# A change to a kernel

A Trainium2 kernel in Tile. Each change is traced through the code before it is run; then its result is given, and at the end why.

## The inputs

From the reference program:

~~~python
D_MODEL = 1024
BATCH = 1
SEQ = 256
DEPTH = 1
HEAD_DIM = 64
BRANCH_WIDTH = D_MODEL // 2
N_BRANCHES = 4
N_HEADS = BRANCH_WIDTH // HEAD_DIM
SSM_HEADS = N_HEADS
SSM_GROUPS = 2
SSM_STATE = 128
SSM_CONV = 4
SSM_CHUNK = 256
SSM_BC = SSM_GROUPS * SSM_STATE
SSM_CONV_DIM = BRANCH_WIDTH + 2 * SSM_BC
MOBA_BLOCK = 256
MOBA_TOPK = 3
MOBA_Q_CHUNK = 64
FOX_Q_BLOCK = 128
SWA_WINDOW = 128
SWA_KV_HEADS = 2
REL_BUCKETS = 32
REL_MAX_EXACT = REL_BUCKETS // 2
REL_MAX_DISTANCE = 1024
N_BIAS_HEADS = 2 * N_HEADS
D_FF = 256 * math.ceil(8 * D_MODEL / 3 / 256)
NORM_EPS = 1e-6
SPLIT_SIZES = (
    BRANCH_WIDTH,
    SSM_CONV_DIM,
    SSM_HEADS,
    3 * BRANCH_WIDTH,
    3 * BRANCH_WIDTH,
    N_HEADS,
    BRANCH_WIDTH,
    2 * SWA_KV_HEADS * HEAD_DIM,
    N_BRANCHES * D_MODEL,
)
D_IN_PROJ = sum(SPLIT_SIZES)
SPLIT_POINTS = [int(v) for v in np.cumsum(SPLIT_SIZES)[:-1]]
DEPTH_2 = 2
N_MIXERS = 2
HG_HEADS = 8
HG_DK = D_MODEL // HG_HEADS
HG_CHUNK = 64
def setup_inputs(seed=0):
    out = dict(first_inputs(seed))
    for name, value in second_inputs(seed + 1).items():
        if name != "x":
            out[name + "_2"] = value
    return out
def setup_inputs(seed=0):
    import zlib
    import numpy as np
    out = dict(_drawn_inputs(seed))
    spreads = {}
    factors = {'conv_b': 3.041,
     'sinks': 2.7,
     'norm_mix_2': 2.747,
     'norm_ffn_2': 3.103,
     'norm_final_2': 8.113,
     'hgrn_lb_2': 7.265,
     'hgrn_norm_2': 4.163,
     'lru_conv_b_2': 8.106,
     'lru_ba_2': 64.0,
     'lru_bx_2': 60.647}
    for name, (base, spread) in spreads.items():
        noise = np.random.default_rng([zlib.crc32(name.encode()), seed]).standard_normal(out[name].shape)
        drawn = base * np.exp(spread * noise) if base else spread * noise
        out[name] = jnp.asarray(drawn.astype(out[name].dtype))
    for name, factor in factors.items():
        out[name] = (out[name] * factor).astype(out[name].dtype)
    return out
~~~

## The kernel

This version passes the check below. Parts that the changes do not touch are left out, as marked.

~~~python
from contextlib import ExitStack
import numpy as np
import concourse.bass as bass
import concourse.tile as tile
from concourse import mybir
from concourse.masks import make_identity
F32 = mybir.dt.float32
F32R = mybir.dt.float32r
I32 = mybir.dt.int32
AF = mybir.ActivationFunctionType
ALU = mybir.AluOpType
AX = mybir.AxisListType
P = 128
D = 1024
S = 256
FF = 2816
EPS = 1e-6
NEG = -1.0e30
NV = 383
BUCKET_START = list(range(17)) + [21, 27, 35, 46, 59, 77, 99, 128, 166, 216]
def bucket_onehot():
    m = np.zeros((33, 2, NV), np.float32)
    for v in range(NV):
        d = 255 - v
        b = sum(1 for s in BUCKET_START if s <= max(d, 0)) - 1
        for g, lim in enumerate((256, 128)):
            if 0 <= d < lim:
                m[b, g, v] = 1.0
            else:
                m[32, g, v] = 1.0
    return m
COLS = [("norm_mix", 8), ("norm_ffn", 8), ("norm_final", 8), ("norm_mix_2", 16), ("norm_ffn_2", 16), ("conv_w", 32),
# ... lines 33 to 59 left out
class Build:
    def __init__(self, tc, a):
        self.tc, self.nc, self.a = tc, tc.nc, a
        self.uid = 0
        self.turn = 0
        self.share = 0
        self.parts = 2
    def nm(self, s):
        self.uid += 1
        return f"{s}_{self.uid}"
    def acc(self):
        return self.ps_acc.tile([P, 512], F32, tag="acc", name=self.nm("acc"))
    def tp(self):
        return self.ps_tp.tile([P, 512], F32, tag="tp", name=self.nm("tp"))
    def split(self, hi, lo, src, eng=None):
        self.nc.scalar.copy(hi, src)
        (eng or self.nc.vector).tensor_tensor(lo, src, hi.bitcast(F32), op=ALU.subtract)
    def split_scaled(self, hi, lo, src, col):
        self.nc.scalar.activation(hi, src, AF.Copy, scale=col)
        self.nc.vector.scalar_tensor_tensor(lo, src, col, hi.bitcast(F32), op0=ALU.mult, op1=ALU.subtract)
    def weights(self, dmas, nk, ncols):
        nc = self.nc
        raw = self.wraw.tile([P, 2048], F32, tag="raw", name=self.nm("raw"))
# ... lines 83 to 85 left out
        step = max(1, min(nk, 1024 // ncols))
        for k0 in range(0, nk, step):
            n = min(step, nk - k0)
            hi = self.wspl.tile([P, 1024], F32R, tag="whi", name=self.nm("whi"))
            lo = self.wspl.tile([P, 1024], F32R, tag="wlo", name=self.nm("wlo"))
# ... lines 91 to 95 left out
    def split_engine(self):
        self.turn += 1
        return self.nc.gpsimd if self.share and self.turn % self.share == 0 else self.nc.vector
    def wunit(self, w, k0, nk, c0, ncols):
        src = w[k0 * P:(k0 + nk) * P, c0:c0 + ncols].rearrange("(k p) c -> p k c", p=P)
        n = self.parts
        self.parts = 1
        def load(r3):
            for i in range(n):
                ks = slice(i * nk // n, (i + 1) * nk // n)
                self.nc.sync.dma_start(r3[:, ks], src[:, ks])
        return self.weights(load, nk, ncols)
    def mm3(self, ps, sh, sl, mh, ml, start, stop):
        mm = self.nc.tensor.matmul
        mm(ps, sh, mh, start=start, stop=False)
        mm(ps, sh, ml, start=False, stop=False)
        mm(ps, sl, mh, start=False, stop=stop)
    def gemm_a(self, hk, w, chunks, apart=0):
        K = len(hk)
        ps = [[self.acc() for _ in range(2)] for _ in chunks]
        nk = 2048 // max(c[1] for c in chunks)
        nk = 8 if nk >= 8 else 4
        late = []
        for k0 in range(0, K, nk):
            n = min(nk, K - k0)
            for ci, (c0, ncols) in enumerate(chunks):
                wk = self.wunit(w, k0, n, c0, ncols)
                for t in range(2):
                    for k in range(n):
                        if t and k0 >= K - apart:
                            late.append((ci, k0 + k, ncols, wk[k]))
                        else:
                            self.mm_a(ps[ci][t], t, hk, k0 + k, ncols, wk[k])
        for ci, k, ncols, wk in late:
            self.mm_a(ps[ci][1], 1, hk, k, ncols, wk)
        return ps
    def mm_a(self, ps, t, hk, k, ncols, wk):
        ts = slice(t * P, (t + 1) * P)
        h, l = hk[k]
        self.mm3(ps[:, :ncols], h[:, ts], l[:, ts], *wk, k == 0, k == len(hk) - 1)
    def gemm_b(self, hk, w, c0, nblk):
        wk = self.wunit(w, 0, 8, c0, nblk * P)
        return [self.block_b(hk, wk, slice(b * P, (b + 1) * P)) for b in range(nblk)]
    def block_b(self, hk, wk, cs):
        n, m = len(hk), cs.stop - cs.start
        ps = self.acc()[:m, :S]
        for k in range(n):
            self.mm3(ps, wk[k][0][:, cs], wk[k][1][:, cs], hk[k][0], hk[k][1], k == 0, k == n - 1)
        return ps
    def norm_input(self, x, n, t, wcol, hi, lo, ss):
        nc = self.nc
        xc = x[:, t, n * 512:(n + 1) * 512]
        junk = self.tmp.tile([P, 512], F32, tag="junk", name=self.nm("junk"), bufs=1)
        if ss is not None:
            nc.scalar.activation(junk, xc, AF.Square, accum_out=ss[:, t, n:n + 1])
        ps = self.tp()
        for j in range(4):
            nc.tensor.transpose(ps[:, j * P:(j + 1) * P], xc[:, j * P:(j + 1) * P], self.ident)
        tsc = self.tmp.tile([P, 4, P], F32, tag="tsc", name=self.nm("tsc"))
        nc.vector.tensor_tensor(tsc, ps.rearrange("p (k c) -> p k c", k=4),
                                wcol[:, n * 4:(n + 1) * 4].unsqueeze(2).to_broadcast([P, 4, P]), op=ALU.mult)
        sl = slice(t * P, (t + 1) * P)
        self.split(hi[n][:, :, sl], lo[n][:, :, sl], tsc)
    def new_h(self):
        hi = [self.hp.tile([P, 4, S], F32R, tag=f"hh{n}", name=self.nm("hh")) for n in range(2)]
        lo = [self.hp.tile([P, 4, S], F32R, tag=f"hl{n}", name=self.nm("hl")) for n in range(2)]
        hk = [(hi[n][:, j], lo[n][:, j]) for n in range(2) for j in range(4)]
        return hi, lo, hk
    def stat(self):
        return self.small.tile([P, 2, 2], F32, tag="ss", name=self.nm("ss"))
    def rstd(self, ss, scale=1.0 / D):
        nc = self.nc
        r = self.small.tile([P, 2], F32, tag="rstd", name=self.nm("rstd"))
        nc.vector.tensor_tensor(r, ss[:, :, 0], ss[:, :, 1], op=ALU.add)
        self.rsqrt(r, r, scale)
        return r
    def rsqrt(self, out, sumsq, scale):
        nc = self.nc
        nc.vector.tensor_scalar(out, sumsq, scale, EPS, op0=ALU.mult, op1=ALU.add)
        self.invsqrt(out)
    def invsqrt(self, v):
        self.nc.gpsimd.tensor_tensor(v, v, self.mhalf.to_broadcast(list(v.shape)), op=ALU.pow)
    def row(self, r):
        made = []
        def get():
            if not made:
                made.append(self.make_row(r))
            return made[0]
        return get
    def make_row(self, r):
        nc = self.nc
        ps = self.tp()
        for t in range(2):
            dg = self.tmp.tile([P, P], F32, tag="dg", name=self.nm("dg"))
            nc.vector.tensor_scalar(dg, self.ident, r[:, t:t + 1], None, op0=ALU.mult)
            nc.tensor.matmul(ps[:, t * P:(t + 1) * P], self.ones, dg, start=True, stop=True)
        rr = self.small.tile([P, S], F32, tag="rrow", name=self.nm("rrow"))
        nc.scalar.copy(rr, ps[:, :S])
        return rr
    def to_T(self, src, hi, lo, t, nblk=4, scale=None, c0=0):
        nc = self.nc
        ps = self.tp()
# ... lines 198 to 201 left out
        if scale is None:
            self.split(h, l, p3)
        elif len(scale) == 1:
            self.split_scaled(h, l, p3, scale[0])
        else:
            for j in range(nblk):
                self.split_scaled(h[:, j], l[:, j], p3[:, j], scale[j])
    def constants(self):
        nc, a, c = self.nc, self.a, self.const
        self.ident = c.tile([P, P], F32, name="ident")
        make_identity(nc, self.ident)
        self.mhalf = c.tile([P, 1], F32, name="mhalf")
        nc.vector.memset(self.mhalf, -0.5)
        self.ones = c.tile([P, P], F32, name="ones")
        nc.vector.memset(self.ones, 1.0)
        self.ones_r = c.tile([P, P], F32R, name="ones_r")
        nc.vector.tensor_copy(self.ones_r, self.ones)
        self.cmask = c.tile([P, 3, P], F32, name="cmask")
# ... lines 220 to 224 left out
        pc = c.tile([P, sum(n for _, n in COLS)], F32, name="pcol")
# ... lines 226 to 230 left out
    def bcast_row(self, ap, n, pool, tag):
        t = pool.tile([P, n], F32, tag=tag, name=self.nm(tag))
        self.nc.gpsimd.dma_start(t, bass.AP(ap.tensor, ap.offset, [[0, P], [1, n]]))
        return t
    def swiglu(self, hk, r, wg, g0, wu, u0, wd, x, finish, apart=0):
        nc = self.nc
        with self.tc.tile_pool(name=self.nm("ffn"), bufs=1) as fp:
            ah = fp.tile([P, FF // P, S], F32R, name=self.nm("ah"))
            al = fp.tile([P, FF // P, S], F32R, name=self.nm("al"))
            for c0 in range(0, FF, 512):
                n = min(512, FF - c0)
                psg, psu = self.gemm_pair(hk, wg, g0 + c0, wu, u0 + c0, n, early=c0 == 0)
                for t in range(2):
                    sg = fp.tile([P, 512], F32, tag="sg", name=self.nm("sg"), bufs=3)
                    pr = fp.tile([P, 512], F32, tag="pr", name=self.nm("pr"), bufs=3)
# ... lines 246 to 250 left out
            for n in range(2):
                (ps,) = self.gemm_a(ak, wd, [(n * 512, 512)], apart=apart if n else 0)
                self.residual(x, n, ps, finish)
    def gemm_pair(self, hk, wg, g0, wu, u0, n, early):
        if not early:
            return self.gemm_a(hk, wg, [(g0, n)])[0], self.gemm_a(hk, wu, [(u0, n)])[0]
        ps = [[self.acc() for _ in range(2)] for _ in range(2)]
        for k0 in (0, 4):
            for i, (w, c0) in enumerate(((wg, g0), (wu, u0))):
                wk = self.wunit(w, k0, 4, c0, n)
                for t in range(2):
                    ts = slice(t * P, (t + 1) * P)
                    for k in range(4):
                        h, l = hk[k0 + k]
                        self.mm3(ps[i][t][:, :n], h[:, ts], l[:, ts], *wk[k],
                                 k0 + k == 0, k0 + k == 7)
        return ps
    def residual(self, x, n, ps, finish):
        for t in range(2):
            xc = x[:, t, n * 512:(n + 1) * 512]
            self.nc.vector.tensor_tensor(xc, ps[t], xc, op=ALU.add)
            finish(n, t)
    def mixer(self, hk, r, rr, x, finish):
        nc, a, tc = self.nc, self.a, self.tc
        w_in = a["w_in"][0]
        with tc.tile_pool(name="yT", bufs=3) as ytp, tc.tile_pool(name="att", bufs=1) as at, \
                tc.tile_pool(name="mdram", bufs=1, space=bass.MemoryType.DRAM) as dr:
            yT = []
            def new_yT():
                h = ytp.tile([P, 4, S], F32R, tag="yh", name=self.nm("yh"))
                l = ytp.tile([P, 4, S], F32R, tag="yl", name=self.nm("yl"))
                yT.append([(h[:, j], l[:, j]) for j in range(4)])
                return h, l
            skew = dr.tile([2, 8, P, NV], F32, name="skew")
            def skew_bias():
                oh = at.tile([33, 2, NV], F32, tag="pt", name="oh", bufs=1)
                nc.gpsimd.dma_start(oh, a["onehot"])
                rb = self.col["rel_bias"][0:33]
                for g in range(2):
                    ps = self.tp()
                    nc.tensor.matmul(ps[:8, :NV], rb[:, g * 8:(g + 1) * 8], oh[:, g], start=True, stop=True)
                    rv = at.tile([8, NV], F32, tag="y", name=self.nm("rv"), bufs=1)
                    nc.vector.tensor_copy(rv, ps[:8, :NV])
                    nc.gpsimd.dma_start(skew[g], rv.unsqueeze(1).to_broadcast([8, P, NV]))
            mb = ExitStack()
            mp = mb.enter_context(tc.tile_pool(name="mamba", bufs=1))
            Q = 40
            wk = self.weights(lambda r3: nc.sync.dma_start(r3, a["w_heads"]), 8, Q)
            ps = self.block_b(hk, wk, slice(0, Q))
            hc = self.col["heads"][:Q]
            sm = at.tile([Q, 2], F32, name="sm")
# ... lines 302 to 305 left out
            v, e = (mp.tile([Q, S], F32, tag="mt", name=self.nm("dt"), bufs=2) for _ in range(2))
            w, d = (mp.tile([Q, S], F32, tag="cv", name=self.nm("dt"), bufs=2) for _ in range(2))
            sp, ac = (mp.tile([Q, S], F32, name=f"dt{i}") for i in range(2))
            nc.vector.tensor_tensor(v, ps[:Q], rr()[:Q], op=ALU.mult)
            nc.vector.tensor_scalar(v, v, hc[:, 0:1], sm[:, 0:1], op0=ALU.add, op1=ALU.mult)
            self.softplus(sp, v, e, w, d)
            nc.vector.tensor_scalar(e, sp, sm[:, 1:2], None, op0=ALU.mult)
            nc.vector.tensor_tensor_scan(ac, self.ones[:Q, 0:1].to_broadcast([Q, S]), e, 0.0, op0=ALU.mult, op1=ALU.add)
            acd = dr.tile([Q, S], F32, name="acd")
            nc.gpsimd.dma_start(acd, ac)
            tcol = at.tile([P, 2, 2, Q], F32, name="tcol")
# ... lines 317 to 325 left out
            def rows4(h0):
                rw = mp.tile([P, 4, S], F32, tag="rows", name=self.nm("rows"), bufs=1)
                nc.gpsimd.dma_start(rw, bass.AP(acd.tensor, acd.offset + h0 * S, [[0, P], [S, 4], [1, S]]))
                return rw
            self.mamba(hk, r, rr, w_in, mp, rows4, dtc, acol, new_yT(), skew_bias)
            mb.close()
            def bias4(g, heads):
                t = at.tile([P, 4, 384], F32, tag="bias", name=self.nm("bias"), bufs=1)
                i = 0
                for h0, n in heads:
                    base = skew[g, h0]
                    nc.gpsimd.dma_start(t[:, i:i + n, P:], bass.AP(base.tensor, base.offset + 127,
                                                                [[NV - 1, P], [P * NV, n], [1, S]]))
                    i += n
                return t
            def forget4(gi):
                t = at.tile([P, 4, 384], F32, tag="bias", name=self.nm("bias"), bufs=1)
                nc.gpsimd.dma_start(t[:, :, P:], bass.AP(acd.tensor, acd.offset + (32 + 4 * gi) * S,
                                                       [[0, P], [S, 4], [1, S]]))
                for i in range(4):
                    h = 4 * gi + i
                    nc.scalar.activation(t[:, i, :P], t[:, i, P:2 * P], AF.Identity, scale=-1.0, bias=ccol[:, 0, h:h + 1])
                    nc.scalar.activation(t[:, i, P:], t[:, i, P:], AF.Identity, scale=-1.0, bias=ccol[:, 1, h:h + 1])
                for c0 in (0, 2 * P):
                    nc.gpsimd.affine_select(t[:, :, c0:c0 + P], t[:, :, c0:c0 + P], pattern=[[0, 4], [-1, P]],
                                            compare_op=ALU.is_ge, fill=NEG, base=0, channel_multiplier=1)
                return t
            def load_qkv(c0):
                out = []
                for i in range(2):
                    t = at.tile([P, 4, S], F32, tag="qk", name=self.nm("qk"), bufs=3)
                    for u in range(2):
                        for b, ps in enumerate(self.gemm_b(hk, w_in, c0 + i * 512 + u * 256, 2)):
                            nc.vector.tensor_tensor(t[:, 2 * u + b], ps, rr(), op=ALU.mult)
                    out.append(t)
                v = at.tile([P, 2, 512], F32, tag="v", name=self.nm("v"), bufs=1)
                (ps,) = self.gemm_a(hk, w_in, [(c0 + 1024, 512)])
                for t in range(2):
                    nc.scalar.activation(v[:, t], ps[t], AF.Copy, scale=r[:, t:t + 1])
                return out[0], out[1], v
            qT, kT, v = load_qkv(1544)
            self.attention(at, qT, lambda j: kT[:, j], lambda t, h: v[:, t, h * 64:(h + 1) * 64],
                           lambda gi: bias4(0, [(4 * gi, 4)]), 2 * P, None, False, new_yT())
            gts = {}
            gp = tc.tile_pool(name="gates", bufs=1)
# ... lines 371 to 374 left out
            qT3 = at.tile([P, 4, S], F32, tag="qk", name=self.nm("qk"), bufs=3)
            pq = [self.acc() for _ in range(4)]
            for k0 in (0, 4):
                raw = self.wraw.tile([P, 2048], F32, tag="raw", name=self.nm("raw"))
                nc.sync.dma_start(raw.rearrange("p (k c) -> p k c", k=4),
                                  w_in[k0 * P:(k0 + 4) * P, 4624:5136].rearrange("(k p) c -> p k c", p=P))
                for u in range(2):
                    hi = self.wspl.tile([P, 1024], F32R, tag="whi", name=self.nm("whi"))
                    lo = self.wspl.tile([P, 1024], F32R, tag="wlo", name=self.nm("wlo"))
                    for k in range(2):
                        ks, rs = (slice((o + k) * 512, (o + k + 1) * 512) for o in (0, 2 * u))
                        self.split(*(v[:, ks].rearrange("p (j g c) -> p g j c", j=4, g=2) for v in (hi, lo)),
                                   raw[:, rs].rearrange("p (g j c) -> p g j c", g=2, j=4))
                    for j in range(4):
# ... lines 389 to 391 left out
            for j in range(4):
                nc.vector.tensor_tensor(qT3[:, j], pq[j][:, :S], rr(), op=ALU.mult)
            kd = at.tile([P, S], F32, name="kd")
            for ps in self.gemm_b(hk, w_in, 5136, 1):
                nc.vector.tensor_tensor(kd, ps, rr(), op=ALU.mult)
            dv = at.tile([P, 2, P], F32, name="dv")
            def gate_tile(i):
                if i not in gts:
                    gts[i] = gpool.tile([P, 2, D], F32, tag="gate", name=self.nm("gate"), bufs=3)
                return gts[i]
            def gate_evict(ps, c0, n, skip=0):
                for t in range(2):
                    c = c0
                    while c < c0 + n:
                        i, o = divmod(c, D)
                        m = min(D - o, c0 + n - c)
                        nc.scalar.activation(gate_tile(i)[:, t, o:o + m], ps[t][:, skip + c - c0:skip + c - c0 + m],
                                             AF.Sigmoid, scale=r[:, t:t + 1])
                        c += m
            (ps,) = self.gemm_a(hk, w_in, [(5264, 320)])
# ... lines 412 to 419 left out
            acc = gpool.tile([P, 2, D], F32, name="bacc")
            sh, sl = [], []
            for i in range(4):
# ... lines 423 to 426 left out
                for n in range(2):
                    if i == 3:
                        sh.append(ytp.tile([P, 4, S], F32R, tag="yh", name=self.nm("sh")))
                        sl.append(ytp.tile([P, 4, S], F32R, tag="yl", name=self.nm("sl")))
                    (ps,) = self.gemm_a(yT[i], a["w_branch"][0, i], [(n * 512, 512)])
                    for t in range(2):
# ... lines 433 to 436 left out
                        else:
                            tm = gpool.tile([P, 512], F32, tag="gtm", name=self.nm("gtm"), bufs=1)
# ... lines 439 to 447 left out
    def softplus(self, out, v, e, w, d):
        nc = self.nc
        nc.vector.scalar_tensor_tensor(e, v, -1.0, v, op0=ALU.mult, op1=ALU.min)
        nc.scalar.activation(e, e, AF.Exp)
        nc.vector.tensor_scalar(w, e, 1.0, None, op0=ALU.add)
        nc.scalar.activation(out, w, AF.Ln)
        nc.vector.tensor_scalar(d, w, -1.0, None, op0=ALU.add)
        nc.vector.tensor_tensor(d, e, d, op=ALU.subtract)
        nc.vector.tensor_tensor(out, out, d, op=ALU.add)
        nc.vector.scalar_tensor_tensor(out, v, 0.0, out, op0=ALU.max, op1=ALU.add)
    def conv4(self, out, xin, wcol, bcol):
        nc = self.nc
        nc.vector.tensor_scalar(out, xin[:, 0:S], wcol[0], bcol, op0=ALU.mult, op1=ALU.add)
        for k in range(1, 4):
            nc.vector.scalar_tensor_tensor(out, xin[:, k:k + S], wcol[k], out, op0=ALU.mult, op1=ALU.add)
    def mamba(self, hk, r, rr, w_in, mp, rows4, dtc, acol, yT, then):
        nc, a = self.nc, self.a
        cw, cb = self.col["conv_w"], self.col["conv_b"]
        xsT = mp.tile([P, 4, S], F32, tag="x4", name="xsT")
        bcT = mp.tile([P, 4, S], F32, name="bcT")
        for b in (4, 6, 0, 2):
            for j, ps in enumerate(self.gemm_b(hk, w_in, 512 + b * P, 2)):
                blk = b + j
                xin = mp.tile([P, S + 3], F32, tag="xin", name=self.nm("xin"), bufs=2)
                nc.gpsimd.memset(xin[:, 0:3], 0.0)
                nc.vector.tensor_tensor(xin[:, 3:], ps, rr(), op=ALU.mult)
                cv = mp.tile([P, S], F32, tag="cv", name=self.nm("cv"), bufs=2)
                self.conv4(cv, xin, [cw[:, k * 8 + blk:k * 8 + blk + 1] for k in range(4)], cb[:, blk:blk + 1])
                nc.scalar.activation(bcT[:, blk - 4] if blk >= 4 else xsT[:, blk], cv, AF.Silu)
        then()
        cbm = []
        for g in range(2):
# ... lines 480 to 483 left out
            c = mp.tile([P, 384], F32, tag="cbm", name=self.nm("cbm"), bufs=2)
            nc.vector.tensor_tensor(c, ps[:, :384], self.cmask.rearrange("p a b -> p (a b)"), op=ALU.mult)
            cbm.append(c)
        xs = mp.tile([P, 2, 512], F32, name="xs")
        xc = mp.tile([P, 2, 512], F32, name="xc")
# ... lines 489 to 496 left out
        zs = mp.tile([P, 2, 512], F32, tag="x4", name="zs")
# ... lines 498 to 500 left out
        for h in range(8):
            if h % 4 == 0:
                rw = rows4(h)
            R = rw[:, h % 4]
            m = mp.tile([P, 384], F32, tag="mt", name=self.nm("mt"), bufs=2)
# ... lines 506 to 508 left out
            nc.vector.tensor_tensor(m, m, cbm[h // 4], op=ALU.mult)
            hs = slice(h * 64, (h + 1) * 64)
            nc.tensor.matmul(y0[:, hs], m[:, 0:P], xc[:, 0, hs], start=True, stop=True)
            nc.tensor.matmul(y1[:, hs], m[:, P:2 * P], xc[:, 0, hs], start=True, stop=False)
            nc.tensor.matmul(y1[:, hs], m[:, 2 * P:], xc[:, 1, hs], start=False, stop=True)
        dsk = self.col["d_skip"]
        ssa = self.small.tile([P, 2], F32, tag="ssa", name="ssa")
        ra = self.small.tile([P, 2], F32, tag="ra", name="ra")
        for t, y in enumerate((y0, y1)):
# ... lines 518 to 520 left out
            nc.vector.tensor_tensor(xs[:, t], xs[:, t], zs[:, t], op=ALU.mult)
            nc.scalar.activation(xc[:, t], xs[:, t], AF.Square, accum_out=ssa[:, t:t + 1])
            nw = self.col["ssm_norm_w"]
            self.to_T(xs[:, t], yT[0], yT[1], t, 4, scale=[nw[:, j:j + 1] for j in range(4)])
        self.rsqrt(ra, ssa, 1.0 / 512)
        self.rstd_a = [ra[:, t:t + 1] for t in range(2)]
    def attention(self, at, qT, kT, v, bias, own0, sinks, split_heads, yT):
        nc = self.nc
        y = at.tile([P, 2, 512], F32, tag="y", name=self.nm("y"), bufs=1)
        for gi in range(2):
            bt = bias(gi)
            sp = at.tile([P, 4, 384], F32, tag="sp", name=self.nm("sp"), bufs=2)
            if split_heads:
                sel = lambda par: slice(2 * par, 2 * par + 2)
                idx = lambda par, jj: 2 * par + jj
                head = lambda i: 4 * (i // 2) + 2 * gi + i % 2
            else:
                sel = lambda par: slice(par, 4, 2)
                idx = lambda par, jj: 2 * jj + par
                head = lambda i: 4 * gi + i
            mx = self.small.tile([P, 2, 4], F32, tag="mx", name=self.nm("mx"))
            sm = self.small.tile([P, 2, 4], F32, tag="sm", name=self.nm("sm"))
            for qt in range(2):
                W = P * (qt + 1)
                o = P * qt
                ps = [self.tp() for _ in range(2)]
                for jj in range(2):
                    for par in range(2):
                        pr = slice(64 * par, 64 * par + 64)
                        nc.tensor.matmul(ps[par][:, jj * W:(jj + 1) * W], qT[pr, 2 * gi + jj, qt * P:(qt + 1) * P],
                                         kT(2 * gi + jj)[pr, :W], start=True, stop=True)
                for par in range(2):
                    b = bt[:, sel(par), P:] if qt else bt[:, sel(par), own0:own0 + P]
                    nc.vector.scalar_tensor_tensor(sp[:, sel(par), o:o + W],
                                                   ps[par][:, :2 * W].rearrange("p (j c) -> p j c", j=2), 0.125, b,
                                                   op0=ALU.mult, op1=ALU.add)
                nc.vector.tensor_reduce(mx[:, qt], sp[:, :, o:o + W], axis=AX.X, op=ALU.max)
            if sinks is not None:
# ... lines 559 to 562 left out
                es = self.small.tile([P, 2, 4], F32, tag="es", name=self.nm("es"))
# ... lines 564 to 566 left out
            for qt in range(2):
                o, W = P * qt, P * (qt + 1)
                for i in range(4):
                    nc.scalar.activation(sp[:, i, o:o + W], sp[:, i, o:o + W], AF.Exp, bias=mx[:, qt, i:i + 1],
                                         accum_out=sm[:, qt, i:i + 1])
            if sinks is not None:
                nc.vector.tensor_tensor(sm, sm, es, op=ALU.add)
            nc.vector.reciprocal(sm, sm)
            pt = at.tile([P, 3, 4, P], F32, tag="pt", name=self.nm("pt"), bufs=1)
# ... lines 576 to 581 left out
            for i in range(4):
                c0, c1 = (slice(qt * 256 + i * 64, qt * 256 + i * 64 + 64) for qt in range(2))
                h = head(i)
                nc.tensor.matmul(po[:, c0], pt[:, 0, i], v(0, h), start=True, stop=True)
                nc.tensor.matmul(po[:, c1], pt[:, 1, i], v(0, h), start=True, stop=False)
                nc.tensor.matmul(po[:, c1], pt[:, 2, i], v(1, h), start=False, stop=True)
            for qt in range(2):
                src = po[:, qt * 256:(qt + 1) * 256]
                if split_heads:
                    src = src.rearrange("p (a b d) -> p a b d", a=2, b=2)
                    dst = y[:, qt].rearrange("p (a b d) -> p a b d", a=2, b=4)[:, :, 2 * gi:2 * gi + 2]
                    f = sm[:, qt].rearrange("p (a b) -> p a b", a=2).unsqueeze(3).to_broadcast([P, 2, 2, 64])
                else:
                    src = src.rearrange("p (a d) -> p a d", a=4)
                    dst = y[:, qt, gi * 256:(gi + 1) * 256].rearrange("p (a d) -> p a d", a=4)
                    f = sm[:, qt].unsqueeze(2).to_broadcast([P, 4, 64])
                nc.vector.tensor_tensor(dst, src, f, op=ALU.mult)
        for t in range(2):
            self.to_T(y[:, t], yT[0], yT[1], t)
    def hgrn(self, hk, r, rr, x, finish):
        nc, a, tc = self.nc, self.a, self.tc
        w = a["hgrn_w_in_2"][0]
        LV = (64, 32, 16, 8, 4, 2, 1)
        with tc.tile_pool(name="hgrn", bufs=1) as hp:
            lbp = self.col["hgrn_lb_2"]
            lb = hp.tile([P, 8], F32, name="lb")
            om = hp.tile([P, 8], F32, name="om")
            lt = hp.tile([P, 2, 8], F32, name="lt")
# ... lines 610 to 618 left out
            for L in LV:
                nb = 64 // L
                m = hp.tile([P, nb, L], F32, name=f"mask{L}")
# ... lines 622 to 627 left out
            v = hp.tile([P, 2, D], F32, name="hv")
            gs = hp.tile([P, 2, D], F32, name="hg")
            oh = [hp.tile([P, 4, S], F32R, name=f"oh{g}") for g in range(2)]
            ol = [hp.tile([P, 4, S], F32R, name=f"ol{g}") for g in range(2)]
            qkf = []
            for g in range(2):
                q, k, f = (hp.tile([P, 4, S], F32, tag=n, name=self.nm(n), bufs=2) for n in ("hq", "hk", "hf"))
                qkf.append((q, k, f))
                for c in range(2):
                    h0 = 4 * g + 2 * c
                    for i, ps in enumerate(self.gemm_b(hk, w, h0 * P, 2)):
                        u = hp.tile([P, S], F32, tag="u", name=self.nm("u"), bufs=3)
                        nc.vector.tensor_tensor(u, ps, rr(), op=ALU.mult)
                        sg = hp.tile([P, S], F32, tag="sgq", name=self.nm("sgq"), bufs=2)
                        nc.scalar.activation(sg, u, AF.Sigmoid)
                        nc.gpsimd.tensor_tensor(q[:, 2 * c + i], u, sg, op=ALU.mult)
                    for i, ps in enumerate(self.gemm_b(hk, w, D + h0 * P, 2)):
                        h = h0 + i
                        u = hp.tile([P, S], F32, tag="u", name=self.nm("u"), bufs=3)
                        nc.vector.tensor_tensor(u, ps, rr(), op=ALU.mult)
                        fj, kj = f[:, 2 * c + i], k[:, 2 * c + i]
                        nc.scalar.activation(fj, u, AF.Sigmoid)
                        nc.scalar.activation(kj, u, AF.Sigmoid, scale=-1.0)
                        nc.vector.tensor_scalar(fj, fj, om[:, h:h + 1], lb[:, h:h + 1], op0=ALU.mult, op1=ALU.add)
                        nc.vector.tensor_scalar(kj, kj, om[:, h:h + 1], None, op0=ALU.mult)
# ... lines 653 to 657 left out
            for g in range(2):
                self.hgrn_v(hp, hk, w, r, v, gs, g)
                self.hgrn_out(hp, g, *sts[g], v, gs, oh[g], ol[g])
            ok = [(oh[g][:, j], ol[g][:, j]) for g in range(2) for j in range(4)]
            ps = self.gemm_a(ok, a["hgrn_w_out_2"][0], [(0, 512), (512, 512)])
            for n in range(2):
                self.residual(x, n, ps[n], finish)
    def hgrn_v(self, hp, hk, w, r, v, gs, g):
        nc = self.nc
        (ps,) = self.gemm_a(hk, w, [(2 * D + g * 512, 512)])
        for t in range(2):
            nc.scalar.activation(v[:, t, g * 512:(g + 1) * 512], ps[t], AF.Copy, scale=r[:, t:t + 1])
        (ps,) = self.gemm_a(hk, w, [(3 * D + g * 512, 512)])
        for t in range(2):
            o = gs[:, t, g * 512:(g + 1) * 512]
            nc.scalar.activation(o, ps[t], AF.Sigmoid, scale=r[:, t:t + 1])
            nc.vector.scalar_tensor_tensor(o, ps[t], r[:, t:t + 1], o, op0=ALU.mult, op1=ALU.mult)
    def hgrn_scores(self, hp, q, k, f, masks, LV):
        nc = self.nc
        st = hp.tile([P, 4, 2, P], F32, tag="st", name=self.nm("st"), bufs=2)
        pr = hp.tile([P, 4 * S], F32, tag="pr", name=self.nm("pr"))
        ph = hp.tile([P, 4 * S], F32R, tag="ph", name=self.nm("ph"))
        pl = hp.tile([P, 4 * S], F32R, tag="pl", name=self.nm("pl"))
# ... lines 681 to 683 left out
        for i in range(2):
            ps = self.tp()
            cs = slice(i * 512, (i + 1) * 512)
            nc.tensor.matmul(ps, self.ones_r, ph[:, cs], start=True, stop=False)
            nc.tensor.matmul(ps, self.ones_r, pl[:, cs], start=False, stop=True)
# ... lines 689 to 692 left out
        G = f.rearrange("p h (n u) -> p (h n) u", u=2)
        for L in LV[::-1]:
            def halves(t):
                return t.rearrange("p h (n u l) -> p (h n) u l", u=2, l=L)
            n, nb = 512 // L, 64 // L
            ps = self.tp()
            for h in range(4):
                for t in range(2):
                    c = (h * 2 + t) * 64
                    ts = slice(t * P, (t + 1) * P)
                    nc.tensor.matmul(ps[:, c:c + 64], k[:, h, ts],
                                     q[:, h, ts].rearrange("p (n u l) -> p n u l", u=2, l=L)[:, :, 1],
# ... lines 705 to 711 left out
            if L < 64:
                G2 = hp.tile([P, n], F32, tag=f"G{L}", name=self.nm("G"), bufs=2)
                nc.vector.tensor_tensor(G2, G[:, :, 0], G[:, :, 1], op=ALU.mult)
                G = G2.rearrange("p (n u) -> p n u", u=2)
            yield None
        ps = self.tp()
        for h in range(4):
            nc.tensor.matmul(ps[:, h * P:(h + 1) * P], k[:, h, :P], q[:, h, P:], start=True, stop=True)
        sx = hp.tile([P, 4, P], F32, tag="sx", name=self.nm("sx"), bufs=2)
        nc.scalar.copy(sx.rearrange("p h c -> p (h c)"), ps)
        yield st, sx
    def hgrn_out(self, hp, g, st, sx, v, gs, oh, ol):
        nc = self.nc
        for t in range(2):
            po = self.tp()
            for h in range(4):
                hs = slice(h * P, (h + 1) * P)
                vs = slice((4 * g + h) * P, (4 * g + h + 1) * P)
                if t:
                    nc.tensor.matmul(po[:, hs], sx[:, h], v[:, 0, vs], start=True, stop=False)
                nc.tensor.matmul(po[:, hs], st[:, h, t], v[:, t, vs], start=t == 0, stop=True)
            so = self.small.tile([P, 4], F32, tag="so", name=self.nm("so"))
            junk = self.tmp.tile([P, 512], F32, tag="junk", name=self.nm("junk"), bufs=1)
            for h in range(4):
                hs = slice(h * P, (h + 1) * P)
                nc.scalar.activation(junk[:, hs], po[:, hs], AF.Square, accum_out=so[:, h:h + 1])
            self.rsqrt(so, so, 1.0 / P)
            on = hp.tile([P, 512], F32, tag="on", name=self.nm("on"), bufs=2)
            nc.vector.tensor_tensor(on.rearrange("p (h c) -> p h c", h=4), po.rearrange("p (h c) -> p h c", h=4),
                                    so.unsqueeze(2).to_broadcast([P, 4, P]), op=ALU.mult)
            nc.vector.tensor_tensor(on, on, gs[:, t, g * 512:(g + 1) * 512], op=ALU.mult)
            self.to_T(on, oh, ol, t, 4, scale=[self.col["hgrn_norm_2"]])
    def lru(self, hk, r, rr, x, finish):
        nc, a, tc = self.nc, self.a, self.tc
        w = a["lru_w_in_2"][0]
        with tc.tile_pool(name="lru", bufs=1) as lp:
            cw, cb = self.col["lru_conv_w_2"], self.col["lru_conv_b_2"]
            ba, bx = self.col["lru_ba_2"], self.col["lru_bx_2"]
            nl, e, wv, d, c8 = (lp.tile([P, 8], F32, name=f"lam{i}") for i in range(5))
            nc.vector.tensor_scalar(nl, self.col["lru_lambda_2"], -1.0, None, op0=ALU.mult)
            self.softplus(c8, nl, e, wv, d)
            nc.vector.tensor_scalar(c8, c8, 8.0, None, op0=ALU.mult)
            hs = lp.tile([P, 8, S], F32, name="hs")
            yg = lp.tile([P, 8, S], F32, name="yg")
            oh = [lp.tile([P, 4, S], F32R, name=f"loh{g}") for g in range(2)]
            ol = [lp.tile([P, 4, S], F32R, name=f"lol{g}") for g in range(2)]
            uc = [lp.tile([P, 4, S], F32, name=f"uc{g}") for g in range(2)]
            rg, ig, av = ([lp.tile([P, 4, S], F32, tag=nm, name=self.nm(nm), bufs=1 + (nm != "av")) for g in range(2)]
                          for nm in ("rg", "ig", "av"))
            def conv(n):
                g, m = divmod(n, 2)
                for i, ps in enumerate(self.gemm_b(hk, w, D + n * 256, 2)):
                    b = 2 * n + i
                    xin = lp.tile([P, S + 3], F32, tag="xin", name=self.nm("xin"), bufs=4)
                    nc.gpsimd.memset(xin[:, 0:3], 0.0)
                    nc.vector.tensor_tensor(xin[:, 3:], ps, rr(), op=ALU.mult)
                    self.conv4(uc[g][:, 2 * m + i], xin, [cw[:, k * 8 + b:k * 8 + b + 1] for k in range(4)],
                               cb[:, b:b + 1])
                uh = lp.tile([P, 2, S], F32R, tag="uh", name=self.nm("uh"), bufs=3)
                ul = lp.tile([P, 2, S], F32R, tag="ul", name=self.nm("ul"), bufs=3)
                self.split(uh, ul, uc[g][:, 2 * m:2 * m + 2])
                return [(uh[:, i], ul[:, i]) for i in range(2)]
            def gate(n, uk):
                g, m = divmod(n, 2)
                def load(r3):
                    for i, nm in enumerate(("lru_wa_2", "lru_wx_2")):
                        nc.sync.dma_start(r3[:, 2 * i:2 * i + 2], a[nm][0, n].rearrange("(k p) c -> p k c", p=P))
                wk = self.weights(load, 4, 256)
                for i in range(2):
                    b = 2 * n + i
                    cs = slice(i * P, (i + 1) * P)
                    for dst, k0, bias in ((rg[g], 0, ba), (ig[g], 2, bx)):
                        ps = self.block_b(uk, wk[k0:k0 + 2], cs)
                        nc.scalar.activation(dst[:, 2 * m + i], ps, AF.Sigmoid, bias=bias[:, b:b + 1])
            def scan(g):
                th = rg[g]
                nc.vector.tensor_tensor(th, th, c8[:, 4 * g:4 * g + 4].unsqueeze(2).to_broadcast([P, 4, S]), op=ALU.mult)
                sq = lp.tile([P, 4, S], F32, tag="sq", name=self.nm("sq"))
                nc.scalar.activation(av[g], th, AF.Exp, scale=-1.0)
                nc.scalar.activation(th, th, AF.Tanh)
                nc.scalar.activation(sq, av[g], AF.Square)
                nc.vector.scalar_tensor_tensor(th, sq, 1.0, th, op0=ALU.add, op1=ALU.mult)
                nc.scalar.activation(th, th, AF.Sqrt)
                nc.gpsimd.tensor_tensor(ig[g], ig[g], uc[g], op=ALU.mult)
                nc.vector.tensor_tensor(ig[g], ig[g], th, op=ALU.mult)
                for i in range(4):
                    nc.vector.tensor_tensor_scan(hs[:, 4 * g + i], av[g][:, i], ig[g][:, i], 0.0, op0=ALU.mult, op1=ALU.add)
            def out(n):
                for i, ps in enumerate(self.gemm_b(hk, w, n * 256, 2)):
                    b = 2 * n + i
                    nc.vector.tensor_tensor(yg[:, b], ps, rr(), op=ALU.mult)
                    nc.scalar.activation(yg[:, b], yg[:, b], AF.Gelu_apprx_tanh)
            def merge(g):
                for n in range(2):
                    bs, gs = slice(4 * g + 2 * n, 4 * g + 2 * n + 2), slice(2 * n, 2 * n + 2)
                    nc.vector.tensor_tensor(yg[:, bs], hs[:, bs], yg[:, bs], op=ALU.mult)
                    self.split(oh[g][:, gs], ol[g][:, gs], yg[:, bs])
            uk = {}
            for step, n in [('conv', 0), ('out', 0), ('conv', 1), ('conv', 2), ('gate', 0), ('conv', 3), ('gate', 1), ('scan', 0), ('gate', 2), ('gate', 3), ('scan', 1), ('out', 1), ('out', 2), ('merge', 0), ('out', 3), ('merge', 1)]:
                if step == "conv":
                    uk[n] = conv(n)
                elif step == "gate":
                    gate(n, uk[n])
                else:
                    {"out": out, "scan": scan, "merge": merge}[step](n)
            ok = [(oh[g][:, j], ol[g][:, j]) for g in range(2) for j in range(4)]
            ps = self.gemm_a(ok, a["lru_w_out_2"][0], [(0, 512), (512, 512)])
            for n in range(2):
                self.residual(x, n, ps[n], finish)
    def body(self):
        nc, a, tc = self.nc, self.a, self.tc
        with ExitStack() as es:
            en = es.enter_context
            self.const = en(tc.tile_pool(name="const", bufs=1))
            self.xp = en(tc.tile_pool(name="xp", bufs=1))
            self.hp = en(tc.tile_pool(name="hp", bufs=1))
            self.small = en(tc.tile_pool(name="small", bufs=2))
            self.tmp = en(tc.tile_pool(name="tmp", bufs=2))
            self.wraw = en(tc.tile_pool(name="wraw", bufs=4))
            self.wspl = en(tc.tile_pool(name="wspl", bufs=4))
            self.ps_acc = en(tc.tile_pool(name="psacc", bufs=4, space=bass.MemoryType.PSUM))
            self.ps_tp = en(tc.tile_pool(name="pstp", bufs=4, space=bass.MemoryType.PSUM))
            x = self.xp.tile([P, 2, D], F32, name="x")
            for n in range(2):
                for t in range(2):
                    nc.sync.dma_start(x[:, t, n * 512:(n + 1) * 512], a["x"][0, t * P:(t + 1) * P, n * 512:(n + 1) * 512])
            self.constants()
            col = self.col
            state = {}
            def begin(wcol):
                state["ss"] = self.stat()
                state["hi"], state["lo"], state["hk"] = self.new_h()
                state["w"] = wcol
            def finish(n, t):
                self.norm_input(x, n, t, state["w"], state["hi"], state["lo"], state["ss"])
# ... lines 847 to 850 left out
            r = self.rstd(state["ss"])
            rr = self.row(r)
            hk = state["hk"]
            begin(col["norm_ffn"])
            self.share = 0
            self.mixer(hk, r, rr, x, finish)
            self.share = 0
            r, hk = self.rstd(state["ss"]), state["hk"]
            wc = self.const.tile([P, 8], F32, name="wc")
# ... lines 860 to 862 left out
            wf = self.bcast_row(a["norm_final"], D, wfs.enter_context(tc.tile_pool(name="wf1", bufs=1)), "wf")
            ss2 = self.stat()
            def finish_block(n, t):
                finish(n, t)
                xc = x[:, t, n * 512:(n + 1) * 512]
                nc.vector.tensor_tensor(xc, xc, wf[:, n * 512:(n + 1) * 512], op=ALU.mult)
                junk = self.tmp.tile([P, 512], F32, tag="junk", name=self.nm("junk"), bufs=1)
                nc.scalar.activation(junk, xc, AF.Square, accum_out=ss2[:, t, n:n + 1])
            self.swiglu(hk, r, a["w_ffn_gate"][0], 0, a["w_ffn_up"][0], 0, a["w_ffn_down"][0], x, finish_block)
            wfs.close()
            hk = state["hk"]
            rf = self.small.tile([P, 2], F32, tag="rf", name="rf")
            r = self.small.tile([P, 2], F32, tag="rstd", name=self.nm("rstd"))
            nc.vector.tensor_tensor(rf, state["ss"][:, :, 0], state["ss"][:, :, 1], op=ALU.add)
            nc.vector.tensor_scalar(rf, rf, 1.0 / D, EPS, op0=ALU.mult, op1=ALU.add)
            r2 = self.small.tile([P, 2], F32, tag="rf2", name="rf2")
# ... lines 879 to 884 left out
            self.invsqrt(rf)
            rr = self.row(r)
            for t in range(2):
                nc.gpsimd.tensor_scalar(x[:, t], x[:, t], rf[:, t:t + 1], None, op0=ALU.mult)
            begin(col["norm_ffn_2"][:, 0:8])
            self.share = 0
            self.hgrn(hk, r, rr, x, finish)
            self.share = 0
            r, hk = self.rstd(state["ss"]), state["hk"]
            begin(col["norm_mix_2"][:, 8:16])
            self.swiglu(hk, r, a["ffn_w_in_2"][0], 0, a["ffn_w_in_2"][0], FF, a["ffn_w_out_2"][0], x, finish)
            r, hk = self.rstd(state["ss"]), state["hk"]
            rr = self.row(r)
            begin(col["norm_ffn_2"][:, 8:16])
            self.share = 2
            self.lru(hk, r, rr, x, finish)
            self.share = 0
            r, hk = self.rstd(state["ss"]), state["hk"]
            ss = self.stat()
            wf = self.bcast_row(a["norm_final_2"], D, en(tc.tile_pool(name="wf2", bufs=1)), "wf")
            def last(n, t):
                xc = x[:, t, n * 512:(n + 1) * 512]
                junk = self.tmp.tile([P, 512], F32, tag="junk", name=self.nm("junk"), bufs=1)
                nc.scalar.activation(junk, xc, AF.Square, accum_out=ss[:, t, n:n + 1])
                nc.vector.tensor_tensor(xc, xc, wf[:, n * 512:(n + 1) * 512], op=ALU.mult)
                if n == 1:
                    r = self.small.tile([P, 1], F32, tag="rlast", name=self.nm("rlast"))
                    nc.vector.tensor_tensor(r, ss[:, t, 0:1], ss[:, t, 1:2], op=ALU.add)
                    self.rsqrt(r, r, 1.0 / D)
                    for i in range(2):
                        xh = x[:, t, i * 512:(i + 1) * 512]
                        if i:
                            nc.scalar.activation(xh, xh, AF.Copy, scale=r)
                        else:
                            nc.vector.tensor_scalar(xh, xh, r, None, op0=ALU.mult)
                        eng = nc.scalar if i else nc.sync
                        eng.dma_start(a["out"][0, t * P:(t + 1) * P, i * 512:(i + 1) * 512], xh)
            self.swiglu(hk, r, a["ffn_w_in_2"][1], 0, a["ffn_w_in_2"][1], FF, a["ffn_w_out_2"][1], x, last, apart=6)
_INS = ["x", "w_in", "w_branch", "w_out", "w_ffn_gate", "w_ffn_up", "w_ffn_down", "norm_final", "norm_final_2",
        "hgrn_w_in_2", "hgrn_w_out_2", "lru_w_in_2", "lru_wa_2", "lru_wx_2", "lru_w_out_2", "ffn_w_in_2", "ffn_w_out_2"]
def kernel(**inputs):
# ... lines 926 to 929 left out
    for name, arr in pack(inputs).items():
        arrays[f"in_{name}_dram"] = arr
        args[name] = nc.dram_tensor(f"in_{name}_dram", arr.shape, mybir.dt.from_np(arr.dtype), kind="ExternalInput").ap()
    args["out"] = nc.dram_tensor("out_0_dram", (1, S, D), F32, kind="ExternalOutput").ap()
    with tile.TileContext(nc, schedule_with_timeline_sim=True) as tc:
        Build(tc, args).body()
    r = _run(nc, [arrays], core_ids=[0])
    return r.results[0]["out_0_dram"]
~~~

## The check

Each version is built for the chip and then run in the instruction-level simulator with its race detector on. The run must end, and the outputs must be finite and agree with the reference within bounds. A version can fail by a data race, a semaphore race, a deadlock, NaN or inf, wrong values, a read of memory that it has not written, or a refusal by the build. The simulator fills memory that was never written with NaN and refuses most reads of bytes that still belong to an earlier tile. Tile gives a tile its slot at its first write; tiles of one tag take their slots in the order in which the code first writes them, while other ready work may be reordered; a deadlock over slots is found when the kernel is built.

## Change 1, to the kernel above

~~~diff
--- before.py
+++ after.py
@@ -782,38 +782,62 @@
                     cs = slice(i * P, (i + 1) * P)
                     for dst, k0, bias in ((rg[g], 0, ba), (ig[g], 2, bx)):
                         ps = self.block_b(uk, wk[k0:k0 + 2], cs)
-                        nc.scalar.activation(dst[:, 2 * m + i], ps, AF.Sigmoid, bias=bias[:, b:b + 1])
-            def scan(g):
+                        last = nc.scalar.activation(dst[:, 2 * m + i], ps, AF.Sigmoid, bias=bias[:, b:b + 1])
+                return last.ins
+            def decay(g):
                 th = rg[g]
                 nc.vector.tensor_tensor(th, th, c8[:, 4 * g:4 * g + 4].unsqueeze(2).to_broadcast([P, 4, S]), op=ALU.mult)
                 sq = lp.tile([P, 4, S], F32, tag="sq", name=self.nm("sq"))
                 nc.scalar.activation(av[g], th, AF.Exp, scale=-1.0)
-                nc.scalar.activation(th, th, AF.Tanh)
+                last = nc.scalar.activation(th, th, AF.Tanh)
                 nc.scalar.activation(sq, av[g], AF.Square)
                 nc.vector.scalar_tensor_tensor(th, sq, 1.0, th, op0=ALU.add, op1=ALU.mult)
-                nc.scalar.activation(th, th, AF.Sqrt)
                 nc.gpsimd.tensor_tensor(ig[g], ig[g], uc[g], op=ALU.mult)
-                nc.vector.tensor_tensor(ig[g], ig[g], th, op=ALU.mult)
+                return last.ins
+            def scan(g):
+                last = nc.scalar.activation(rg[g], rg[g], AF.Sqrt)
+                nc.vector.tensor_tensor(ig[g], ig[g], rg[g], op=ALU.mult)
                 for i in range(4):
                     nc.vector.tensor_tensor_scan(hs[:, 4 * g + i], av[g][:, i], ig[g][:, i], 0.0, op0=ALU.mult, op1=ALU.add)
+                return last.ins
             def out(n):
                 for i, ps in enumerate(self.gemm_b(hk, w, n * 256, 2)):
-                    b = 2 * n + i
-                    nc.vector.tensor_tensor(yg[:, b], ps, rr(), op=ALU.mult)
-                    nc.scalar.activation(yg[:, b], yg[:, b], AF.Gelu_apprx_tanh)
-            def merge(g):
-                for n in range(2):
-                    bs, gs = slice(4 * g + 2 * n, 4 * g + 2 * n + 2), slice(2 * n, 2 * n + 2)
-                    nc.vector.tensor_tensor(yg[:, bs], hs[:, bs], yg[:, bs], op=ALU.mult)
-                    self.split(oh[g][:, gs], ol[g][:, gs], yg[:, bs])
+                    nc.vector.tensor_tensor(yg[:, 2 * n + i], ps, rr(), op=ALU.mult)
+            def gelu(n):
+                bs = slice(2 * n, 2 * n + 2)
+                nc.scalar.activation(yg[:, bs], yg[:, bs], AF.Gelu_apprx_tanh)
+            def merge(n):
+                g, bs, gs = n // 2, slice(2 * n, 2 * n + 2), slice(2 * (n % 2), 2 * (n % 2) + 2)
+                nc.vector.tensor_tensor(yg[:, bs], hs[:, bs], yg[:, bs], op=ALU.mult)
+                self.split(oh[g][:, gs], ol[g][:, gs], yg[:, bs])
             uk = {}
-            for step, n in [('conv', 0), ('out', 0), ('conv', 1), ('conv', 2), ('gate', 0), ('conv', 3), ('gate', 1), ('scan', 0), ('gate', 2), ('gate', 3), ('scan', 1), ('out', 1), ('out', 2), ('merge', 0), ('out', 3), ('merge', 1)]:
-                if step == "conv":
-                    uk[n] = conv(n)
-                elif step == "gate":
-                    gate(n, uk[n])
-                else:
-                    {"out": out, "scan": scan, "merge": merge}[step](n)
+            uk[0] = conv(0)
+            out(0)
+            gelu(0)
+            for n in (1, 2):
+                uk[n] = conv(n)
+            gate(0, uk[0])
+            uk[3] = conv(3)
+            for n in (1, 2, 3):
+                last = gate(n, uk[n])
+            out(1)
+            with tc.issue_after(last):
+                decay(0)
+                last = decay(1)
+            out(2)
+            with tc.issue_after(last):
+                scan(0)
+                last = scan(1)
+            with tc.issue_after(last):
+                gelu(1)
+            merge(0)
+            merge(1)
+            out(3)
+            with tc.issue_after(last):
+                gelu(2)
+                gelu(3)
+            merge(2)
+            merge(3)
             ok = [(oh[g][:, j], ol[g][:, j]) for g in range(2) for j in range(4)]
             ps = self.gemm_a(ok, a["lru_w_out_2"][0], [(0, 512), (512, 512)])
             for n in range(2):
~~~

### Trace

1. Diff in order, without judgement.
   - `gate`: keeps the last Sigmoid and returns `last.ins`.
   - `decay(g)`: takes over the first part of the old `scan`: the multiply by `c8`, Exp into `av[g]`, Tanh in place, Square into `sq`, the combine into `rg[g]`, and the gpsimd product into `ig[g]`. It returns the Tanh's instruction.
   - `scan(g)`: keeps the Sqrt, the product and the four `tensor_tensor_scan` calls, and returns the Sqrt's instruction.
   - `out`: loses its Gelu, which becomes `gelu(n)` over `yg[:, 2n:2n+2]`.
   - `merge`: is now per column pair `n`, with g = n // 2.
   - The step list becomes straight code with four `tc.issue_after(last)` blocks. Pool tags involved include `rg`, `ig`, `av`, `sq`, `uh`, `ul`, `raw`, `whi`, `wlo`, `acc`.

2. `gate` and its weights. The inner loop runs i = 0, 1 and two destinations, so `last` is the Sigmoid into `ig[g][:, 2m+1]`. The loop `for n in (1, 2, 3)` leaves `last` as the one from gate 3. `self.weights` is called before its users in the same order as its reads. The return value has a writer on every path.

3. The `uh` and `ul` slots: 3 each, four tiles. Is conv(3) able to get a slot? The first writes run conv 0, 1, 2, then gate(0) reads tile 0, then conv(3) takes that slot. gate(0) depends only on conv(0), weights and `acc`, so tile 0 is released. This closes.

4. `gelu(n)` and `merge(n)` indices. n = 0: `yg[:, 0:2]`, g = 0, gs = 0:2. n = 1: 2:4, g = 0, gs = 2:4. n = 3: 6:8, g = 1, gs = 2:4. All eight blocks of `yg` are written by `out(0..3)`, then by `gelu(0..3)`, then read by `merge(0..3)`; every `oh[g]` and `ol[g]` column is written before `ok` is used. `hs[:, 0:8]` is written by scan(0) and scan(1) before merge. The Gelu operand is [128, 2, 256] in SBUF, legal for ScalarE. This closes.

5. PSUM `acc` slots: 4. Each `out(n)` opens two `acc` tiles, both read by a VectorE multiply inside `out`. Does a block hold one of them? The multiplies into `yg` are outside the `issue_after` blocks, and those blocks add edges only on ScalarE. No `acc` tile waits on a Gelu any longer. This closes.

6. `sq`: tag `sq`, no bufs, so the pool's 1. decay(0) writes it by Square and reads it by the combine; both lie before decay(1)'s Square in the code. Tile 0 of `sq` can be released without anything from `scan`. This closes.

7. `av`. The creating line is `rg, ig, av = ([lp.tile(..., tag=nm, ..., bufs=1 + (nm != "av")) for g in range(2)] for nm in ("rg", "ig", "av"))`. Each inner list is built while its own `nm` is current. For rg: 1 + True = 2. For ig: 2. For av: 1 + False = 1. So `av[0]` and `av[1]` share one slot of [4, 256] fp32, 4096 bytes per partition.

8. Who uses `av[0]`? Its first write is Exp in decay(0). Its readers are Square in decay(0) and, in `scan(0)`, `tensor_tensor_scan(hs[:, i], av[0][:, i], ig[0][:, i], ...)` for i = 0 to 3. A tile's slot is released only after all its accessors, so after the fourth scan of group 0.

9. Previously the order was scan(0) in full, and then scan(1), whose Exp was the first write of `av[1]`. All readers of `av[0]` stood earlier in the code, so one slot sufficed. After the change the order is decay(0), decay(1), out(2), scan(0), scan(1). The Exp of decay(1), `nc.scalar.activation(av[1], th, AF.Exp, scale=-1.0)`, is traced before any `tensor_tensor_scan` on `av[0]`.

10. Question: can Tile run scan(0) ahead of decay(1) and so escape? Other ready work may be reordered, and scan(0)'s Sqrt reads only `rg[0]`, which decay(0) completes. Without a further edge an escape might exist. The edge is the second block: `last = decay(1)` gives the Tanh of group 1, and `with tc.issue_after(last): scan(0)` puts a NoSync edge from that Tanh to each ScalarE instruction traced in the block, the Sqrt of scan(0) among them.

11. The chain, link by link.
    - Exp of decay(1) needs the `av` slot, so it waits for the release of `av[0]`.
    - That release waits for the four scans of scan(0).
    - Each scan reads `ig[0]`, so it waits for `tensor_tensor(ig[0], ig[0], rg[0])`.
    - That product reads `rg[0]` after the Sqrt of scan(0).
    - The Sqrt waits by the `issue_after` edge for the Tanh of decay(1).
    - The Tanh writes `th` = `rg[1]` in place, and the Exp of decay(1) reads the same `rg[1]` earlier in the code. This write-after-read dependency puts the Tanh behind the Exp.

    The chain returns to its first link, so it is a cycle.

12. Does anything break a link? No second `av` slot exists: the tag `av` is used nowhere else in this pool and its bufs is 1. The Tanh cannot pass the Exp, since the same bytes are read and then overwritten. The edge names ScalarE, on which both Tanh and Sqrt run. No order of ready work satisfies all six links.

13. Remaining places. `rg` and `ig` have 2 slots for 2 tiles each, so `decay(1)` does not contend for them. The gpsimd product `ig[g] * uc[g]` has all operands in SBUF. The third and fourth blocks hold Gelu behind scan(1)'s Sqrt, whose own ancestors all precede it; they add no second cycle. The SBUF total is unchanged, as no tile is added.

14. Weighing. Every ordering question apart from `av` closed: indices, PSUM slots, `uh` slots and written-before-read. The single `av` slot with decay(1) traced before scan(0), locked in by the `issue_after` edge, is certain on every schedule and is found while scheduling, before any simulated value exists. A stale read cannot come first, because the slot is not handed over at all. The forecast is a deadlock over slots, reported when the kernel is built.

Verdict before the run: it deadlocks (chance of passing: 4 in 100).

### Result

The version deadlocked.

~~~text
DeadlockException: Deadlock detected!
Tile av_1304_7611 (needed by I-8223, InstActivation from kernel.py::791) is waiting for a slot of tag 'av' of pool 'lru' (bufs=1); all of that tag's slots are held by av_1303_7610.
Tile whi_1426_8453 (needed by I-8455, InstTensorCopy from kernel.py::75) is waiting for a slot of tag 'whi' of pool 'wspl' (bufs=4); all of that tag's slots are held by whi_1416_8385, whi_1418_8389, whi_1421_8419, whi_1423_8423.
Tile raw_1467_8655 (needed by I-8656, InstDMACopy from kernel.py::106) is waiting for a slot of tag 'raw' of pool 'wraw' (bufs=4); all of that tag's slots are held by raw_1425_8451, raw_1430_8485, raw_1457_8587, raw_1462_8621.
If the tiles on a line above must be live at the same time, raise bufs= for their tag or give some of them another tag.
  line 958, in kernel: with tile.TileContext(nc, schedule_with_timeline_sim=True) as tc:
~~~

## Trying a fix

Steps 7 to 12 found this fault: av_1304_7611, needed by I-8223 at kernel.py::791, waits for the one `av` slot of pool `lru`, held by av_1303_7610. Both tiles are now live together, so a repair supplies a second slot and keeps the grouped ScalarE order.

~~~diff
--- before.py
+++ after.py
@@ -757,5 +757,5 @@
             ol = [lp.tile([P, 4, S], F32R, name=f"lol{g}") for g in range(2)]
             uc = [lp.tile([P, 4, S], F32, name=f"uc{g}") for g in range(2)]
-            rg, ig, av = ([lp.tile([P, 4, S], F32, tag=nm, name=self.nm(nm), bufs=1 + (nm != "av")) for g in range(2)]
+            rg, ig, av = ([lp.tile([P, 4, S], F32, tag=nm, name=self.nm(nm), bufs=2) for g in range(2)]
                           for nm in ("rg", "ig", "av"))
             def conv(n):
~~~

With two `av` slots for two tiles, the Exp of `decay(1)` waits for no scan, and every ordering edge points forward. The `whi` and `raw` waits should go too, as `w_out` weights were held for `ok`. The new risk is space: 4096 more bytes per partition. Printed tiles in this phase total roughly 183 KiB against about 208 usable, with left-out constants likely small. `sq` is released inside each `decay`, so a second cycle is unlikely. Chance of passing: 93 in 100.

The patched version passed the check.

The run confirms that a second `av` slot lets the build finish and that the extra 4096 bytes per partition fit. It does not confirm the total of roughly 183 KiB, and the patched version was not run on a chip. The patch cures the fault, adds no order and keeps the whole change. It gives up only that space.

## Why change 1 failed

The rule that decides the case is the statement under "The check" that a tile gets its slot at its first write, joined to an added order edge that keeps the slot's holder from finishing first. Before the change, `scan` did everything for group 0 before the Exp of group 1, with no such edge, so one `av` slot sufficed.

On a chip. The build stops while the instructions are being ordered, so no program exists and nothing reaches a chip.

The trace in hindsight. The forecast was right. Steps 7 to 11 decided it: step 7 counts one `av` slot, step 10 asks whether reordering could escape and finds the edge that forbids it, and step 11 closes six links. The run of the patched version, which changes only that slot count, bears them out.

One step is false in a side remark. Step 5 says "No `acc` tile waits on a Gelu any longer", but in the old `out` the Gelu read and wrote `yg[:, b]` only, and the `acc` tile was read by the multiply alone, so none waited on it before either.

The trace did not foresee the `whi` and `raw` lines. They were knock-on stalls, since the second `av` slot alone ended them. No second fault showed.

To carry over. When a change splits a per-group routine into phases and runs phase one for all groups before phase two, count the `bufs` of each tag that lives across the phases, and check whether any edge, such as a new `issue_after` edge, stops the scheduler from finishing one group first.
